# A change to a kernel

A Trainium2 kernel in raw Bass. Each change is traced through the code before it is run; then its result is given, and at the end why.

## The inputs

From the reference program:

~~~python
D_MODEL = 1024
BATCH = 1
SEQ = 512
DEPTH = 1
DEC_BATCH = 8
DEC_SEQ = 4
PAST_LEN = 256
PAGE_SIZE = 128
RET_HEADS = 4
RET_DK = 128
RET_DV = 128
RET_WIDTH = RET_HEADS * RET_DV
RET_CHUNK = 128
MOBA_HEADS = 8
MOBA_DH = 64
MOBA_WIDTH = MOBA_HEADS * MOBA_DH
MOBA_BLOCK = 256
MOBA_TOPK = 3
MOBA_QBLOCK = 128
N_GROUPS = 4
EXPERTS_PER_GROUP = 8
N_EXPERTS = N_GROUPS * EXPERTS_PER_GROUP
EXPERT_TOPK = 2
EXPERT_HIDDEN = 128
ALPHA = (2 * DEPTH) ** 0.25
BETA = (8 * DEPTH) ** -0.25
LN_EPS = 1e-5
W_IN = 4 * RET_WIDTH + 3 * MOBA_WIDTH + 2 * D_MODEL
kernel_name = "hybrid_retention_moba_hmoe_step"
F32 = jnp.float32
~~~

The reference program's inputs, by name, type and shape:

~~~text
x_prompt: float32 [1, 512, 1024]
x_sample: float32 [8, 4, 1024]
cache_k: float32 [1, 20, 128, 8, 64]
cache_v: float32 [1, 20, 128, 8, 64]
state_ret: float32 [1, 8, 4, 128, 128]
page_table: int32 [8, 2]
w_in: float32 [1, 1024, 5632]
b_merge: float32 [1, 2048]
gn_g: float32 [1, 512]
w_br_ret: float32 [1, 512, 1024]
w_br_moba: float32 [1, 512, 1024]
w_out: float32 [1, 1024, 1024]
ln1_g: float32 [1, 1024]
ln1_b: float32 [1, 1024]
w_router_group: float32 [1, 1024, 4]
b_router_group: float32 [1, 4]
w_router_expert: float32 [1, 4, 1024, 8]
b_router_expert: float32 [1, 4, 8]
w_exp_gate: float32 [1, 32, 1024, 128]
w_exp_up: float32 [1, 32, 1024, 128]
w_exp_down: float32 [1, 32, 128, 1024]
ln2_g: float32 [1, 1024]
ln2_b: float32 [1, 1024]
~~~

## The kernel

This version passes the check below. Parts that the changes do not touch are left out, as marked.

~~~python
from contextlib import ExitStack
import numpy as np
import concourse.bass as bass
from concourse import mybir
F32 = mybir.dt.float32
F32R = mybir.dt.float32r
I32 = mybir.dt.int32
U32 = mybir.dt.uint32
ALU = mybir.AluOpType
ACT = mybir.ActivationFunctionType
AX = mybir.AxisListType.X
P = 128
D = 1024
KD = D // P
NP, NS = 512, 32
T = NP + NS
HALF = T // 2
TT = NP // P + 1
# ... lines 19 to 21 left out
RH, MH, DH = 4, 8, 64
G = 512
NE, NG, EPG = 32, 4, 8
# ... lines 25 to 38 left out
MK, RK, RV, RG, MV, RQ, MQ = range(7)
# ... lines 40 to 45 left out
CO = {}
_o = 0
for _n, _w in _CW:
    CO[_n] = (_o, _w)
# ... lines 50 to 96 left out
class Chain:
    def __init__(self, eng, sem):
        self.eng, self.sem, self.n = eng, sem, 0
# ... lines 100 to 105 left out
    def link(self, ins):
        self.wait(self.mark(ins))
def hybrid_step(nc, xT_d, x_d, w_tiles, w_out_d, w_router, b_router, b_merge, gn_g, ln1_g, ln1_b, ln2_g, ln2_b,
# ... lines 109 to 111 left out
    with ExitStack() as ctx:
        def sb(name, shape, dt=F32):
            return ctx.enter_context(nc.sbuf_tensor(name, shape, dt))
        def sem(name):
            return ctx.enter_context(nc.semaphore(name))
        OM, TM = 0, 2560
        XT = TM + 5 * 2560
        FM = XT + KD * T
# ... lines 120 to 124 left out
        def under(pad, tensors):
            with ExitStack() as here:
                if pad:
                    here.enter_context(nc.sbuf_tensor(f"pad_{tensors[0][0]}", [P, pad], F32))
                return [here.enter_context(nc.sbuf_tensor(n, shape, F32R)) for n, shape in tensors]
        w_hi1, w_lo1 = under(0, [("w_hi1", [P, D]), ("w_lo1", [P, D])])
        o_r, = under(FM, [("o_parts", [P, 16, T])])
        M_LO, R_LO, M_HI, R_HI = 0, 4, 8, 12
# ... lines 133 to 135 left out
        def tile3(base, a, b, rows=P):
            return arena[0:rows, base:base + a * b].rearrange("p (a b) -> p a b", a=a)
# ... lines 138 to 141 left out
        rk_t, rv_t, rg_t, mv_t = (tm[:, g] for g in (RK, RV, RG, MV))
        x_tm = tile3(0, TT, D)
        def expert(s):
            if s >= 8:
                return (cst[:, P:P + EW], scratch[:, 2048:2048 + EW],
                        w_ring[:, :, :].rearrange("p a n -> p (a n)")[:, 0:EW])[s - 8]
            at = RING + (s + 5) % 8 * EW
            return arena[:, at:at + EW]
        xa_hi, xa_lo = under(0, [("xa_hi", [P, KD, T]), ("xa_lo", [P, KD, T])])
        oh_lo, oh_hi = under(0, [("slot_in_pair", [P, 2 * TT, P]), ("pair_of_slot", [P, 2 * TT, EVEN])])
        earlier, = under(6912, [("earlier", [P, 2 * P])])
        sel_t, = under(4096, [("selected", [P, TT, NE])])
        sel = sel_t[:]
        wo_late, m_hi = under(0, [("w_out_late", [P, 3, 2, D]), ("merged_hi", [P, 2, KD, P])])
        work = sb("work", [P, 2 * KD * T])
        def wo_part(k, lo):
            return wo_early[:, k, lo, :] if k < 5 else wo_late[:, k - 5, lo, :]
        def wo_raw(k):
            return arena[:, WO + (2 * k + 1) * D:WO + (2 * k + 2) * D] if k < 5 else work[:, (2 * k - 9) * D:(2 * k - 8) * D]
        merged = tile3(XT, KD, T)
        kv_s = tile3(XT, 4, 1024)
        rst = arena[:, XT + 4096:XT + 4352].rearrange("p (u v) -> p u v", u=2)
        xgT = work[:, 2048:4096].rearrange("p (u k t) -> p u k t", u=2, k=KD)
        yo = work[:, 4352:6400].rearrange("p (u n) -> p u n", u=2)
        sg = work[:, 6400:6656].rearrange("p (u n) -> p u n", u=2)
        hid = work[:, 6656:6912].rearrange("p (u n) -> p u n", u=2)
        hidT = work[:, 6912:7168].rearrange("p (u n) -> p u n", u=2)
        picked = arena[:, RING:RING + 8 * D].rearrange("p (t g n) -> p t g n", t=4, g=2)
# ... lines 170 to 181 stand in the diff
        sd = scratch[:, 2560:3584].rearrange("p (u n) -> p u n", u=2)
        past_st = cst[:, CO["room"][0]:CO["room"][0] + 6 * P].rearrange("p (u c v) -> p u c v", u=2, c=3)
        qbd = scratch[:, 3840:4864].rearrange("p (c q) -> p c q", c=4)
        qds = scratch[:, 4864:4992].rearrange("p (h q) -> p h q", h=RH)
        sds = scratch[:, 4992:5120].rearrange("p (h q) -> p h q", h=RH)
        st = tile3(TM, 16, P)
        om_s = arena[:, TM + 2048:TM + 2560]
        bt = w_ring[:, 2, :].rearrange("p (u n) -> p u n", u=2)
        vm = w_ring[:, 3, 0:512].rearrange("p (s v) -> p s v", s=4)
        qm = w_ring[:, 3, 512:1024].rearrange("p (s h q) -> p s h q", s=4, h=RH)
        spare = FM + 16 * T
        kd4, rv4, rg4, xs = (arena[:, spare + n * P:spare + (n + 1) * P] for n in range(4))
        pt_n = tile3(spare + 512, 3, P)
        oTs = tile3(spare + 896, 4, NS)
# ... lines 196 to 199 left out
        gng = arena[:, 2048:2048 + G]
# ... lines 201 to 203 left out
        x1T = w_ring[:, 3, :].rearrange("p (k t) -> p k t", k=KD)
# ... lines 205 to 210 left out
        gstat = sb("gstat", [P, RH * 4 + 1, 6])
        gmv = sb("gmv", [P, RH * 4 + 1, 2])
        gstd = sb("gstd", [P, RH * 4 + 1])
# ... lines 214 to 226 left out
        ps = ctx.enter_context(nc.psum_tensor("ps", [P, 8, 512], F32))
        def C(name, rows=P):
            o, w = CO[name]
            return cst[0:rows, o:o + w]
# ... lines 231 to 234 left out
        s_w = [sem(f"w_tile_loaded{j}") for j in range(4)]
# ... lines 236 to 252 left out
        s_hi = sem("weights_high_parts")
# ... lines 254 to 256 left out
        s_qs = sem("sample_queries_spread")
        s_qm = sem("sample_queries_masked")
        s_vm = sem("sample_values_masked")
        s_bt = sem("distance_biases_ready")
        s_ohm = sem("moba_high_parts")
        s_olo = sem("branch_low_parts")
        s_spl = sem("gate_and_branch_weights_split")
# ... lines 264 to 269 stand in the diff
        s_su = sem("scores_used")
        s_exp = sem("exp_done")
        s_pn = sem("sample_probs_ready")
        s_t = sem("probs_transposed")
        s_tu = sem("probs_copied")
        s_o = sem("products_ready")
        s_ou = sem("products_used")
        s_gst = sem("group_stats_ready")
        s_gsq = sem("group_std_ready")
        s_gn = sem("branch_rows_ready")
        s_ot = sem("branch_transposed")
        s_otc = sem("branch_copied")
# ... lines 282 to 333 left out
        s_yg = [sem(f"rows_loaded{t}") for t in range(TT)]
# ... lines 335 to 348 left out
        def moba(p):
            return [("S", ("moba", p, u, qb)) for qb in range(4) for u in range(2)] + [("B", (p + 1,))]
        def ret(h):
            return [("S", ("ret", h))] + O("rets", h)
        def turned(p):
            return [("T", ("moba", p, u, kb)) for u in range(2) for kb in range(4)]
        def O(*jb):
            return [("O", jb)]
        def inv(p):
            return [("R", ("moba", p, u)) for u in range(2)]
        def skv(g):
            return [("S", ("skv", g, h)) for h in range(RH)]
        ORDER = ([("S", ("inner",))] + moba(0) + [("S", ("samp", 0))] + O("cross", 0) + inv(0) + skv(0)
                 + [("R", ("samp", 0))] + turned(0)
                 + moba(1) + ret(0) + O("pv", 0) + inv(1) + [("T", ("samp", 0))] + O("reto", 0)
                 + ret(1) + O("sampv", 0) + turned(1) + O("sel", 0) + O("reto", 1)
# ... lines 365 to 371 stand in the diff
            return {jb: n for n, jb in enumerate([jb for k, jb in ORDER if k == kind])}
        S_IDX, T_IDX, O_IDX = places("S"), places("T"), places("O")
        nS, nT, nO = len(S_IDX), len(T_IDX), len(O_IDX)
        EXP_IDX = {jb: n for n, jb in enumerate([jb for k, jb in ORDER if k == "S" and jb[0] in ("moba", "samp")])}
        def used(jb):
            return S_IDX[jb] + 1
        def turns_done(jb):
            return T_IDX[jb] + 1
        def done(*jb):
            return O_IDX[jb] + 1
        def logit(u, qb):
            return lg_m[:, u, L_OFF[qb]:L_OFF[qb] + P * (qb + 1)]
        def probs_t(u, kb):
            return pt[:, u, KT_OFF[kb]:KT_OFF[kb] + NP - kb * P]
        def new_past(g):
            return (slice(0, NS), slice(NS, NS + PAST)) if g == 0 else (slice(PAST, PAST + NS), slice(0, PAST))
        def s_bank(jb):
            return S_IDX[jb] % 4
        def t_bank(n):
            return 4 + n % 2
        def o_bank(jb):
            return 6 + O_IDX[jb] % 2
        TILES = [("a", 0), ("b", 0), ("a", 1), ("b", 1)]
        for _n in range(KD):
# ... lines 396 to 401 stand in the diff
        def pair_slots(n):
            return 2 * n % SLOTS, (2 * n + 1) % SLOTS
        def wd(s, half):
            return expert(s)[:, 2 * D + half * 512:2 * D + (half + 1) * 512]
        @block.sync
        def _(sp):
# ... lines 408 to 424 left out
            for j in range(4):
                if j == 1:
                    sp.wait_ge(s_xT[XQ - 2], 16)
                sp.dma_start(w_ring[:, j, :], w_tile(j)).then_inc(s_w[j], 16)
            sp.dma_start(cst[:, P:NCONST], const_d[:, P:NCONST]).then_inc(s_cst, 16)
            def refill(i):
                for j in range(4):
                    sp.wait_ge(s_sp, 4 * i + j - 3)
                    sp.dma_start(w_ring[:, j, :], w_tile(4 * i + j)).then_inc(s_w[j], 16)
# ... lines 434 to 454 left out
            def store_states(g):
                sp.wait_ge(s_su, used(("skv", g, 3)))
                sp.dma_start(sto[:, 4 * g:4 * g + 4], st.rearrange("k (b h) v -> k b h v", b=4)).then_inc(s_sto, 16)
            rpv = ret_prompt.rearrange("d b h k v -> (d b h) k v")
            def store_head(h):
                sp.wait_ge(s_ou, done("rets", h))
                sp.dma_start(rpv[h], rst[:, h % 2]).then_inc(s_rst[h % 2], 16)
            def load_tile(m):
                kind, n = TILES[m]
                sp.dma_start(w_ring[:, m % 4, :], w_tile(TILE_AT[kind][n])).then_inc(s_w[m % 4], 16)
# ... lines 465 to 474 left out
            sp.wait_ge(s_s, used(("samp", 0)))
# ... lines 476 to 481 left out
            sp.wait_ge(s_o, done("sampv", 0))
            key_pages(1)
            store_head(2)
            sp.wait_ge(s_s, used(("samp", 1)))
# ... lines 486 to 488 left out
            sp.wait_ge(s_su, used(("moba", 3, 1, 3)))
# ... lines 490 to 493 left out
            for m in range(4, 3 * KD):
                sp.wait_ge(s_spl, m - 3)
                load_tile(m)
                if m == 12:
                    sp.wait_ge(s_otc, TT + 1)
# ... lines 499 to 501 left out
            sp.wait_ge(s_tile, M_OF[("b", KD - 1)] + 1)
            for k in range(5, KD):
                load_wo(k)
            sp.wait_ge(s_tile, 3 * KD)
            sp.wait_ge(s_sto, 32)
            sp.dma_start(x_tm[:, 0:4, :], x_d[0:NP].rearrange("(t p) n -> p t n", p=P)).then_inc(s_x, 16)
            sp.dma_start(x_tm[0:NS, 4, :], x_d[NP:T]).then_inc(s_x, 16)
# ... lines 509 to 512 left out
            def load_parts(s, rows):
                sp.dma_start(expert(s)[:, 0:GU], rows[:, 0:GU]).then_inc(s_e[s], 16)
                sp.dma_start(expert(s)[:, GU:EW], rows[:, GU:EW]).then_inc(s_ed[s], 16)
# ... lines 516 to 519 left out
            for t in range(TT):
                sp.wait_ge(s_x1, t + 1)
                rows = P if t < 4 else NS
                sp.dma_start(x1_d[t * P:t * P + rows], x_tm[0:rows, t, :]).then_inc(s_x1s, 16)
# ... lines 524 to 550 left out
            for u in range(2):
                sp.wait_ge(s_ys[u], 16 * PAIRS // 2)
            sp.wait_ge(s_ovd, nov + 1)
            for t in range(TT):
                r = P if t < 4 else NS
                both = rows_d[0:2 * T].rearrange("(c x) n -> c x n", c=2)[:, t * P:t * P + r]
                if t < 4:
# ... lines 558 to 564 stand in the diff
            sp.wait_ge(s_finl, 1)
            sp.dma_start(y_sample.rearrange("b l n -> (b l) n"), x_tm[0:NS, 4, :]).then_inc(s_out, 16)
            sp.wait_ge(s_sto, 32)
            sp.wait_ge(s_x1s, 16 * TT)
            for u in range(2):
                sp.wait_ge(s_rst[u], 32)
            sp.wait_ge(s_out, 16 * (2 + TT))
        @block.tensor
        def _(pe):
            mm = nc.tensor.matmul
            def tr(out, in_, rows):
                return nc.tensor.transpose(out, in_, ident[0:rows, 0:rows])
            def split_products(out, b, k_w, x_hi, x_lo, k_x, cols, start, stop):
                w = slice(k_w * P, (k_w + 1) * P)
                mm(out, w_hi[b][:, w], x_hi[:, k_x, cols], start=start, stop=False)
                mm(out, w_hi[b][:, w], x_lo[:, k_x, cols], start=False, stop=False)
                return mm(out, w_lo[b][:, w], x_hi[:, k_x, cols], start=False, stop=stop)
            def project_split(b, bank, half, x_hi, x_lo, first=False):
                for k in range(KD):
                    if first and k % (KD // XQ) == 0:
                        pe.wait_ge(s_xs, k // (KD // XQ) + 1)
                    m = split_products(ps[:, bank, 0:HALF], b, k, x_hi, x_lo, k,
                                       slice(half * HALF, (half + 1) * HALF), k == 0, k == KD - 1)
                return m
            pe.sem_inc(s_tr, 2)
            pe.sem_inc(s_gu, 1)
            def group(i, token_major):
                for j in range(4):
# ... lines 593 to 595 left out
                    project_split(j % 2, 2 * (j % 2), 0, xa_hi, xa_lo, first=j == 0 and token_major)
                    project_split(j % 2, 2 * (j % 2) + 1, 1, xa_hi, xa_lo).then_inc(s_proj, 1)
# ... lines 598 to 602 left out
            def turn(n, j):
# ... lines 604 to 609 left out
                tr(ps[0:NS, b + 1, 0:P], stage[:, j % 2, NP:T], P).then_inc(s_tr, 1)
# ... lines 611 to 618 left out
            def scores(jb):
                k = S_IDX[jb]
                b = s_bank(jb)
                if k >= 4:
                    pe.wait_ge(s_su, k - 3)
# ... lines 624 to 627 left out
                elif jb[0] == "moba":
                    _, p, u, qb = jb
                    rows = slice(u * DH, (u + 1) * DH)
                    m = mm(ps[:, b, 0:P * (qb + 1)], fm[rows, 4 * FM_OF[MQ] + p, qb * P:(qb + 1) * P],
                           fm[rows, 4 * FM_OF[MK] + p, 0:P * (qb + 1)], start=True, stop=True)
                elif jb[0] == "ret":
                    h = jb[1]
                    for c in range(4):
                        cols = slice(c * P, (c + 1) * P)
# ... lines 637 to 650 left out
                else:
                    _, g, h = jb
                    rows = slice(h * NS, (h + 1) * NS)
# ... lines 654 to 658 left out
                m.then_inc(s_s, 1)
            def turns(jb):
                n = T_IDX[jb]
                b = t_bank(n)
                if n >= 2:
                    pe.wait_ge(s_tu, n - 1)
# ... lines 665 to 670 left out
                else:
                    g = jb[1]
                    new, past = new_past(g)
                    pe.wait_ge(s_exp, EXP_IDX[("samp", g)] + 1)
# ... lines 675 to 678 left out
            def products(jb):
                k = O_IDX[jb]
                b = o_bank(jb)
                if k >= 2:
                    pe.wait_ge(s_ou, k - 1)
                if jb[0] == "pv":
                    p = jb[1]
                    for kb in range(4):
                        pe.wait_ge(s_tu, turns_done(("moba", p, 1, kb)))
# ... lines 688 to 690 left out
                elif jb[0] == "reto":
                    h = jb[1]
                    pe.wait_ge(s_su, used(("ret", h)))
                    pe.wait_ge(s_ou, done("rets", h))
                    for c in range(4):
                        cols = slice(c * P, (c + 1) * P)
# ... lines 697 to 700 left out
                elif jb[0] == "rets":
                    h = jb[1]
                    pe.wait_ge(s_kdec, 1)
                    for c in range(4):
                        m = mm(ps[:, b, c * P:(c + 1) * P], rk_t[:, c, h * P:(h + 1) * P], rv_t[:, c, h * P:(h + 1) * P],
                               start=True, stop=True)
                elif jb[0] == "cross":
                    g = jb[1]
                    if g == 0:
                        pe.wait_ge(s_su, used(("inner",)))
                        for h in range(RH):
                            mm(ps[h * NS:(h + 1) * NS, b, 0:P], sds[0:NS, h, :], rv_t[0:NS, 4, h * P:(h + 1) * P],
# ... lines 713 to 715 left out
                    for s in range(4):
                        for h in range(RH):
                            m = mm(ps[h * NS:(h + 1) * NS, b, 0:P], qm[:, s, h, :], st[:, 4 * s + h, :],
                                   start=g == 1 and s == 0, stop=s == 3, skip_group_check=True)
                elif jb[0] == "sampv":
                    g = jb[1]
                    pe.wait_ge(s_tu, turns_done(("samp", g)))
                    pe.wait_ge(s_vp, 128 * (g + 1))
                    for pg in range(NPG):
                        for s in range(4):
                            mm(ps[NS * s:NS * (s + 1), b, :], pt_n[:, pg, NS * s:NS * (s + 1)],
                               kv_s[:, s, pg * 512:(pg + 1) * 512], start=pg == 0, stop=False, skip_group_check=True)
                    m = mm(ps[:, b, :], pt_n[0:NS, 2, :], mv_t[0:NS, 4, :], start=False, stop=True, skip_group_check=True)
                else:
                    g = jb[1]
                    pe.wait_ge(s_ou, done("sampv", g))
                    for c in range(4):
                        m = mm(ps[:, b, c * 16:(c + 1) * 16], om_s[:, c * P:(c + 1) * P], C("fold"), start=True, stop=True)
                m.then_inc(s_o, 1)
# ... lines 735 to 747 stand in the diff
                elif kind == "T":
                    turns(jb)
                elif kind == "O":
# ... lines 751 to 769 stand in the diff
                if n == 0:
                    pe.wait_ge(s_olo, TT + 1)
                    pe.wait_ge(s_ou, nO)
                pe.wait_ge(s_cbu, n + 1)
                for br_, (hi, lo) in enumerate(((R_HI, R_LO), (M_HI, M_LO))):
                    for half in range(2):
                        cols = slice(half * HALF, (half + 1) * HALF)
# ... lines 777 to 787 stand in the diff
                    gate(m)
            def turn_x1(t):
                r = P if t < 4 else NS
                pe.wait_ge(*((s_x1, t + 1) if t < 4 else (s_xh, 1)))
                pe.wait_ge(s_x1c, t)
                for k in range(KD):
                    if t == 4 and k == 4:
                        pe.wait_ge(s_x1, t + 1)
                    m = tr(ps[:, 4 + k // 4, (k % 4) * P:(k % 4) * P + r], x_tm[0:r, t, k * P:(k + 1) * P], r)
                m.then_inc(s_x1t, 1)
            def router(t):
                r = P if t < 4 else NS
                pe.wait_ge(s_x1c, t + 1)
                for k in range(KD):
                    m = mm(ps[0:r, 6, t * 36:(t + 1) * 36], x1T[:, k, 0:r], wr[:, k, :],
# ... lines 803 to 807 left out
            for t in range(TT):
# ... lines 809 to 811 left out
                for half in range(2):
                    out, cols = ps[0:r if t < 4 else 2 * NS, 2 * (t % 2) + half, :], slice(half * 512, (half + 1) * 512)
                    for k in range(KD):
                        if t == 0 and half == 0:
                            if k == 0:
                                pe.wait_ge(s_ml, 1)
                            elif k == KD - 1:
# ... lines 819 to 830 left out
                        hi, lo = m_hi[:, t % 2, k, 0:r], m_lo[:, k, t * P:t * P + r]
# ... lines 832 to 879 left out
            def turn_hidden(n, u):
                pe.wait_ge(s_h, n + 2)
                tr(ps[:, 2 + u, 2 * P:3 * P], hid[:, u], P).then_inc(s_ht, 1)
# ... lines 883 to 906 left out
            with pe.If(nov > 0):
                with pe.Fori(0, nov) as i:
                    pe.wait_ge(s_ovg, 16 * (i + 1))
                    pe.wait_ge(s_xc, PAIRS + 1 + i)
                    for k in range(KD):
                        m = tr(ps[:, k // 4, (k % 4) * P:(k % 4 + 1) * P], xg[0][:, k * P:(k + 1) * P], P)
# ... lines 913 to 919 left out
            pe.wait_ge(s_yl, 1)
            pe.wait_ge(s_ye, PAIRS + nov + 2)
            for t in range(4):
                for half in range(2):
                    mm(ps[:, 2 * t + half, :], scaled_id, x_tm[:, t, half * 512:(half + 1) * 512], start=True, stop=True,
                       skip_group_check=True)
# ... lines 926 to 932 stand in the diff
                        m = mm(ps[0:NS, half, :], stack_s, x_tm[0:3 * NS, t, cols], start=True, stop=True)
                        continue
                    for g in range(2):
                        m = mm(ps[g * CAP:(g + 1) * CAP, 2 * t + half, :], dg[:, g, t], picked[:, t, g, cols],
                               start=False, stop=True, skip_group_check=True)
                m.then_inc(s_fz, 1)
        @block.scalar
        def _(act):
            A = nc.scalar.activation
# ... lines 942 to 951 left out
            def to_stage(i, copied):
                for j in range(4):
# ... lines 954 to 958 left out
                    A(stage[:, j % 2].rearrange("p (h c) -> p h c", h=2), ps[:, 2 * (j % 2):2 * (j % 2) + 2, 0:HALF],
                      ACT.Identity).then_inc(s_pev, 1)
# ... lines 961 to 967 left out
            A(rg_t[0:NS, 4, :], rg_t[0:NS, 4, :], ACT.Silu).then_inc(s_sig, 1)
            act.wait_ge(s_pev, 2 + 4 * MQ)
            for j in range(4):
                act.wait_ge(s_proj, 4 * MQ + j + 1)
                A(fm[:, 4 * FM_OF[MQ] + j, :].rearrange("p (h c) -> p h c", h=2),
                  ps[:, 2 * (j % 2):2 * (j % 2) + 2, 0:HALF], ACT.Identity, scale=DH ** -0.5).then_inc(s_pev, 1)
            act.wait_ge(s_par, 64)
            act.wait_ge(s_cst, 16)
            def biases(p):
                if p == 0:
                    act.wait_ge(s_sp, 27)
                else:
                    act.wait_ge(s_su, used(("moba", p - 1, 1, 3)))
                for u in range(2):
                    m = A(bt[:, u], C("dist"), ACT.Identity, scale=SLOPES[2 * p + u])
                m.then_inc(s_bt, 1)
            def probs(jb):
                act.wait_ge(s_su, used(jb))
                if jb[0] == "moba":
                    _, p, u, qb = jb
                    l, at = logit(u, qb), 4 * u + qb
                    A(l, l, ACT.Exp, bias=nmax[:, at:at + 1], scale=-1.0, accum_out=ssum[:, at:at + 1]).then_inc(s_exp, 1)
                else:
                    A(lg_s[:], lg_s[:], ACT.Exp, bias=nmax_s, scale=-1.0, accum_out=ssum_s).then_inc(s_exp, 1)
            def copy_probs(jb):
                act.wait_ge(s_t, turns_done(jb))
                b = t_bank(T_IDX[jb])
                if jb[0] == "moba":
                    _, p, u, kb = jb
                    if p > 0:
                        act.wait_ge(s_o, done("pv", p - 1))
                    A(probs_t(u, kb), ps[:, b, 0:NP - kb * P], ACT.Identity).then_inc(s_tu, 1)
                else:
                    if jb[1] > 0:
# ... lines 1002 to 1007 stand in the diff
                    probs(jb)
                elif kind == "B" and jb[0] < 4:
                    biases(jb[0])
                elif kind == "T":
                    copy_probs(jb)
                elif kind == "O" and jb[0] == "pv":
                    act.wait_ge(s_o, O_IDX[jb] + 1)
                    A(o_r[:, M_HI + jb[1], 0:NP], ps[:, o_bank(jb), :], ACT.Identity).then_inc(s_ohm, 1)
                elif kind == "O" and jb == ("sel", 1):
                    act.wait_ge(s_ou, done("sel", 1))
                    act.wait_ge(s_qs, 1)
                    A(o_r[:, M_HI:M_HI + 4, NP:T], oTs, ACT.Identity).then_inc(s_otc, 1)
# ... lines 1020 to 1025 stand in the diff
                act.wait_ge(s_tile, m + 1)
                if n >= 2:
# ... lines 1028 to 1042 stand in the diff
            def merged_high(t, k0=0, k1=KD):
                r = P if t < 4 else NS
                if t >= 2:
                    act.wait_ge(s_y, t - 1)
                A(m_hi[:, t % 2, k0:k1, 0:r], merged[:, k0:k1, t * P:t * P + r], ACT.Identity).then_inc(s_mh, 1)
            for m in range(1, 3 * KD):
                if TILES[m][0] != "r":
                    gate_values(m)
# ... lines 1051 to 1059 left out
            def std(n, r):
                act.wait_ge(s_var, n + 1)
                A(lsd[0:r, n:n + 1], lmv[0:r, n % 2, 1:2], ACT.Sqrt, bias=C("eps", r)).then_inc(s_std, 1)
            for t in range(TT):
# ... lines 1064 to 1069 left out
                for q in range(2):
                    m = A(x1T[:, 4 * q:4 * q + 4, 0:r],
                          ps[:, 4 + q, :].rearrange("p (c n) -> p c n", c=4)[:, :, 0:r], ACT.Identity)
                m.then_inc(s_x1c, 1)
            A(earlier[:], cst[:, CO["before"][0]:CO["before"][0] + 2 * P], ACT.Identity).then_inc(s_tri, 1)
            act.wait_ge(s_gexp_i, 1)
            A(dgl, dgl, ACT.Exp).then_inc(s_gexp, 1)
            act.wait_ge(s_gexp_i, 2)
            A(dm, dm, ACT.Exp).then_inc(s_gexp, 1)
# ... lines 1079 to 1085 left out
            def silu(n, u):
                act.wait_ge(s_gu, n + 2)
                A(sg[:, u], ps[:, 2 + u, 0:P], ACT.Silu).then_inc(s_sl, 1)
            def copy_hidden(n, u):
                act.wait_ge(s_ht, n + 1)
                A(hidT[:, u], ps[:, 2 + u, 2 * P:3 * P], ACT.Identity).then_inc(s_hc, 1)
# ... lines 1092 to 1101 left out
            A(yo[:, 1, 512:1024], ps[:, 7, :], ACT.Identity).then_inc(s_yl, 1)
# ... lines 1103 to 1109 left out
            for t in range(TT):
                std(TT + t, P if t < 4 else NS)
                if t < 4:
                    act.wait_ge(s_cen, t + 1)
                    act.wait_ge(s_rs, t + 1)
                    A(x_tm[:, t, :], x_tm[:, t, :], ACT.Identity, scale=lsd[:, TT + t:TT + t + 1]).then_inc(s_nrm, 1)
        @block.gpsimd
        def _(pool):
            pv = nc.gpsimd
            ch = Chain(pool, pool_c)
# ... lines 1120 to 1140 left out
            pv.tensor_tensor(rg_t[0:NS, 4, :], rg_t[0:NS, 4, :], gng[0:NS], ALU.mult).then_inc(s_rg, 1)
# ... lines 1142 to 1164 left out
            pool.wait_ge(s_o, done("cross", 0))
            pool.wait_ge(s_s, used(("skv", 0, 3)))
# ... lines 1167 to 1169 left out
            def gather(dst, at, done):
                pv.indirect_dma_start(dst, None, x1_d, bass.IndirectOffsetOnAxis(at.bitcast(U32), 0),
                                      bounds_check=T - 1, oob_is_err=False).then_inc(done, 16)
            def scatter(at, src, done):
                pv.indirect_dma_start(rows_d, bass.IndirectOffsetOnAxis(at.bitcast(U32), 0), src, None,
                                      bounds_check=ROWS - 1, oob_is_err=False).then_inc(done, 16)
# ... lines 1176 to 1192 left out
            with pool.If(nov > 0):
                with pool.Fori(0, nov) as i:
# ... lines 1195 to 1198 left out
                    pv.tensor_tensor(idle[:], C("eps"), C("eps"), ALU.add).then_inc(s_idle, 1)
# ... lines 1200 to 1202 left out
                    pv.tensor_tensor(idle[:], C("eps"), C("eps"), ALU.add).then_inc(s_idle, 1)
# ... lines 1204 to 1206 left out
                    pv.tensor_tensor(idle[:], C("eps"), C("eps"), ALU.add).then_inc(s_ovd, 1)
            for t in range(TT - 1):
                pool.wait_ge(s_nrm, t + 1)
                pv.tensor_tensor(x_tm[:, t, :], x_tm[:, t, :], ln_b, ALU.add).then_inc(s_fin, 1)
        @block.vector
        def _(dve):
            v = nc.vector
            ch = Chain(dve, dve_c)
# ... lines 1215 to 1219 left out
            def split_weights(b, j, loaded, split_before, done):
                dve.wait_ge(s_w[j], loaded)
                v.tensor_copy(w_hi[b][:], w_ring[:, j, :]).then_inc(s_hi, 1)
                dve.wait_ge(s_hi, split_before + 1)
                v.tensor_tensor(w_lo[b][:], w_ring[:, j, :], w_hi[b][:].bitcast(F32), ALU.subtract).then_inc(done, 1)
# ... lines 1225 to 1242 left out
            for n in range(20, 26):
                dve.wait_ge(s_proj, n + 1)
                split_weights(n % 2, (n + 2) % 4, 16 * ((n + 2) // 4 + 1), n + 2, s_sp)
                if n < 24:
# ... lines 1247 to 1254 left out
                    v.tensor_copy(q[:, NP:T], ps[:, b + 1, NP - HALF:HALF]).then_inc(s_pev, 1)
            dve.wait_ge(s_kst, 32)
            dve.wait_ge(s_rg, 1)
            def scores(jb):
                bank = s_bank(jb)
                dve.wait_ge(s_s, used(jb))
# ... lines 1261 to 1263 left out
                elif jb[0] == "moba":
                    _, p, u, qb = jb
# ... lines 1266 to 1271 left out
                elif jb[0] == "samp":
                    g = jb[1]
                    if g > 0:
                        dve.wait_ge(s_t, turns_done(("samp", 0)))
                    m = v.tensor_tensor_reduce(lg_s[:], ps[:, bank, 0:NS + PAST], C("sbias")[:, NS * g:NS * g + NS + PAST],
                                               -1.0, BIG, ALU.add, ALU.min, nmax_s)
                elif jb[0] == "ret":
                    h = jb[1]
                    if h >= 2:
                        dve.wait_ge(s_o, done("reto", h - 2))
                    m = v.tensor_tensor(sd[:, h % 2].rearrange("p (c n) -> p c n", c=4),
                                        ps[:, bank, :].rearrange("p (c n) -> p c n", c=4),
                                        C("cmask").rearrange("p (h n) -> p h n", h=RH)[:, h:h + 1, :]
                                        .to_broadcast([P, 4, P]), ALU.mult)
                else:
                    _, g, h = jb
                    dve.wait_ge(s_o, done("cross", g))
                    s_ = st.rearrange("p (b h) v -> p b h v", b=4)[:, :, h, :]
                    m = v.scalar_tensor_tensor(s_, s_, float(GAMMAS[h] ** SL),
                                               ps[:, bank, :].rearrange("p (b v) -> p b v", b=4), ALU.mult, ALU.add)
                m.then_inc(s_su, 1)
            def invert(jb):
                if jb[0] == "moba":
                    _, p, u = jb
                    dve.wait_ge(s_exp, EXP_IDX[("moba", p, u, 3)] + 1)
                    ch.link(v.reciprocal(ssum[:, 4 * u:4 * u + 4], ssum[:, 4 * u:4 * u + 4]))
                    for qb in range(4):
                        l = logit(u, qb)
                        v.tensor_scalar(l, l, ssum[:, 4 * u + qb:4 * u + qb + 1], None, ALU.mult).then_inc(s_pn, 1)
                else:
                    dve.wait_ge(s_exp, EXP_IDX[jb] + 1)
                    ch.link(v.reciprocal(ssum_s, ssum_s))
            def products(jb):
                bank = o_bank(jb)
                dve.wait_ge(s_o, O_IDX[jb] + 1)
                if jb[0] == "pv":
                    p = jb[1]
                    dve.wait_ge(s_ohm, p + 1)
                    m = v.tensor_tensor(o_r[:, M_LO + p, 0:NP], ps[:, bank, :], o_r[:, M_HI + p, 0:NP].bitcast(F32),
# ... lines 1311 to 1318 stand in the diff
                    if h >= 2:
                        dve.wait_ge(s_rst[h % 2], 16)
                        dve.wait_ge(s_o, done("reto", h - 2))
                    state = past_st[:, h % 2]
                    ch.link(v.tensor_copy(state[:, 0], ps[:, bank, 0:P]))
                    for c in range(1, 4):
                        m = v.scalar_tensor_tensor(state[:, c] if c < 3 else rst[:, h % 2], state[:, c - 1],
                                                   float(GAMMAS[h] ** P), ps[:, bank, c * P:(c + 1) * P],
                                                   ALU.mult, ALU.add)
                        if c < 3:
                            ch.link(m)
                elif jb[0] == "cross":
                    if jb[1] == 0:
                        m = v.tensor_copy(xs, ps[:, bank, 0:P])
                    else:
                        m = v.tensor_tensor(xs, xs, ps[:, bank, 0:P], ALU.add)
                elif jb[0] == "sampv":
                    if jb[1] > 0:
                        dve.wait_ge(s_o, done("sel", 0))
                    m = v.scalar_tensor_tensor(om_s.rearrange("p (h d) -> p h d", h=MH),
                                               ps[:, bank, :].rearrange("p (h d) -> p h d", h=MH), ssum_s,
                                               C("own").unsqueeze(2).to_broadcast([P, MH, DH]), ALU.mult, ALU.mult)
                else:
                    g = jb[1]
                    m = v.tensor_copy(oTs[:, :, 16 * g:16 * (g + 1)], ps[:, bank, 0:64].rearrange("p (c q) -> p c q", c=4))
                m.then_inc(s_ou, 1)
                if jb[0] == "reto":
                    dve.wait_ge(s_ou, done(*jb))
                    for qb in range(4):
                        m = v.bn_aggr(gmv[:, 4 * jb[1] + qb, :], gstat[:, 4 * jb[1] + qb, :])
                    if jb[1] == RH - 1:
                        m.then_inc(s_gst, 1)
                elif jb == ("cross", 1):
                    dve.wait_ge(s_ou, done(*jb))
                    ch.link(v.bn_stats(gstat[:, 4 * RH, :], xs))
                    v.bn_aggr(gmv[:, 4 * RH, :], gstat[:, 4 * RH, :])
# ... lines 1355 to 1380 stand in the diff
                elif kind == "R":
                    invert(jb)
                elif kind == "O":
                    products(jb)
                elif (kind, jb) == ("N", ("rows",)):
# ... lines 1386 to 1404 stand in the diff
                mg = merged[:, n, :].rearrange("p (h c) -> p h c", h=2)
                tb = t_b.rearrange("p (h c) -> p h c", h=2)
                g = gate_s[:, n % 2].rearrange("p m (h c) -> p m h c", h=2)
                dve.wait_ge(s_mg, n + 2)
                v.tensor_tensor(mg, g[:, 0], ps[:, 4:6, 0:HALF], ALU.mult)
                v.tensor_tensor(tb, g[:, 1], ps[:, 6:8, 0:HALF], ALU.mult).then_inc(s_cbu, 1)
                dve.wait_ge(s_cbu, n + 2)
                v.tensor_tensor(mg, mg, tb, ALU.add).then_inc(s_mg, 1)
            def wo_low(k):
                dve.wait_ge(s_woh, k + 1)
                v.tensor_tensor(wo_part(k, 1), wo_raw(k), wo_part(k, 0).bitcast(F32), ALU.subtract).then_inc(s_wol, 1)
            def merged_low(t, n, k0=0, k1=KD):
                cols = slice(t * P, t * P + (P if t < 4 else NS))
                dve.wait_ge(s_mh, n)
                low = m_lo[:, k0:k1, cols] if t < 4 else m_hi[:, t % 2, :, NS:2 * NS]
                v.tensor_tensor(low, merged[:, k0:k1, cols],
                                m_hi[:, t % 2, k0:k1, 0:P if t < 4 else NS].bitcast(F32), ALU.subtract).then_inc(s_ml, 1)
            for m in range(3, 3 * KD):
                split_tile(m)
# ... lines 1424 to 1434 left out
            def row_stats(n, z, r):
                for q in range(2):
                    m = v.bn_stats(lst[0:r, n % 2, q, :], z[:, q * 512:(q + 1) * 512])
                ch.link(m)
# ... lines 1439 to 1444 left out
            for t in range(TT):
                r = P if t < 4 else NS
                z = x_tm[0:r, t, :]
                for q in range(2):
                    cols = slice(q * 512, (q + 1) * 512)
# ... lines 1450 to 1517 left out
            tt_(dgl, gl, bc(gmax, NG), ALU.subtract).then_inc(s_gexp_i, 1)
# ... lines 1519 to 1525 left out
            tt_(dm, m2, m1, ALU.subtract).then_inc(s_gexp_i, 1)
# ... lines 1527 to 1531 left out
            tt_(sel, s1.rearrange(flat), s2.rearrange(flat), ALU.add).then_inc(s_msk, 1)
# ... lines 1533 to 1555 left out
            both = tmp(160, 2, TT * NE)
# ... lines 1557 to 1648 left out
            def centre(t):
# ... lines 1650 to 1652 left out
                for q in range(2):
                    cols = slice(q * 512, (q + 1) * 512)
# ... lines 1655 to 1668 left out
def kernel(x_prompt, x_sample, cache_k, cache_v, state_ret, page_table, w_in, b_merge, gn_g, w_br_ret, w_br_moba,
# ... lines 1670 to 1685 left out
    both = np.stack([second, branch], 1).reshape(2 * KD, P, D)
# ... lines 1687 to 1720 left out
~~~

## The check

Each version is built for the chip and then run in the instruction-level simulator with its race detector on. The run must end, and the outputs must be finite and agree with the reference within bounds. A version can fail by a data race, a semaphore race, a deadlock, NaN or inf, wrong values, a read of memory that it has not written, or a refusal by the build. The simulator fills memory that was never written with NaN and refuses most reads of bytes that still belong to an earlier tile.

## Change 1, to the kernel above

~~~diff
--- before.py
+++ after.py
@@ -170,12 +170,14 @@
         dg = work[:, 8192:8704].rearrange("p (g t n) -> p g t n", g=2, t=4)
         w_ring = sb("w_ring", [P, 4, D])
         xg = [work[:, 0:1024], work[:, 1024:2048], w_ring[:, 3, :], work[:, 7168:8192]]
+        w_hi2, w_lo2 = under(CO["cmask"][0], [("w_hi2", [P, D]), ("w_lo2", [P, D])])
+        assert CO["cmask"][0] + 2 * D <= CO["sdecay"][0]
         cst = sb("cst", [P, NCONST])
         wr = sb("wr", [P, KD, NG + NE])
         br = sb("br", [P, NG + NE])
         bm = sb("bm", [P, 16])
         w_hi0, w_lo0 = under(3072, [("w_hi0", [P, D]), ("w_lo0", [P, D])])
-        w_hi, w_lo = [w_hi0, w_hi1], [w_lo0, w_lo1]
+        w_hi, w_lo = [w_hi0, w_hi1, w_hi2], [w_lo0, w_lo1, w_lo2]
         scratch = sb("scratch", [P, 5120])
         small = sb("small", [P, 2, 9])
         lg_m = scratch[:, 0:2560].rearrange("p (u n) -> p u n", u=2)
@@ -264,6 +266,9 @@
         s_tile = sem("gate_and_branch_tiles_done")
         s_sig = sem("rg_silu")
         s_rg = sem("rg_gated")
+        s_rr = sem("retention_rows_copied")
+        s_gnm = sem("group_means_scaled")
+        s_nr = sem("retention_rows_scaled")
         dve_c = sem("dve_chain")
         pool_c = sem("pool_chain")
         s_s = sem("scores_ready")
@@ -365,7 +370,8 @@
                  + moba(2) + ret(2) + O("pv", 1) + [("S", ("samp", 1))] + inv(2) + O("cross", 1)
                  + O("reto", 2) + ret(3) + [("R", ("samp", 1))] + turned(2) + skv(1) + O("reto", 3)
                  + moba(3) + O("pv", 2) + [("T", ("samp", 1)), ("N", ("std",)), ("W", (0,))] + inv(3) + O("sampv", 1)
-                 + [("N", ("rows",))] + turned(3) + O("sel", 1) + [("G", (0,))] + O("pv", 3))
+                 + turned(3) + [("N", ("rows",)), ("W", (1,))] + O("sel", 1) + [("G", (0,))]
+                 + [("X", (t,)) for t in range(TT)] + O("pv", 3) + [("G", (1,))])
         KT_OFF = [0, 512, 896, 1152]
         L_OFF = [0, 128, 384, 768]
         def places(kind):
@@ -396,6 +402,10 @@
             TILES += [("r", _n)] + ([("a", _n + 2), ("b", _n + 2)] if _n + 2 < KD else [])
         TILE_AT = {"a": [28 + n for n in range(KD)], "b": [36 + 2 * n for n in range(KD)],
                    "r": [37 + 2 * n for n in range(KD)]}
+        def w_buf(m):
+            return 2 if m == 1 else m % 2
+        def x_bank(t):
+            return (4, 5, 2, 3, 6 + (O_IDX[("pv", 3)] + 1) % 2)[t]
         M_OF = {tile: m for m, tile in enumerate(TILES)}
         def wgu(s, k):
             return expert(s)[:, 2 * k * P:2 * (k + 1) * P]
@@ -558,7 +568,7 @@
                     for g in range(2):
                         sp.dma_start(picked[:, t, g], both[:, g * CAP:(g + 1) * CAP]).then_inc(s_yg[t], 16)
                 else:
-                    sp.dma_start(x_tm[NS:3 * NS, t, :], both).then_inc(s_yg[t], 32)
+                    sp.dma_start(x_tm[NS:3 * NS, t, :], both).then_inc(s_yg[t], 16)
             for t in range(4):
                 sp.wait_ge(s_fin, t + 1)
                 sp.dma_start(y_prompt[0, t * P:(t + 1) * P, :], x_tm[:, t, :]).then_inc(s_out, 16)
@@ -735,13 +745,30 @@
             def gate(m):
                 kind, n = TILES[m]
                 pe.wait_ge(s_spl, m + 1)
-                if m < 2:
+                if m == 0:
                     pe.wait_ge(s_su, nS)
+                elif m == 1:
+                    pe.wait_ge(s_olo, TT)
                 else:
                     pe.wait_ge(s_cgs, 2 * n - 1 if kind == "a" else 2 * n)
                 b = 0 if kind == "a" else 2
-                project_split(m % 2, b, 0, xa_hi, xa_lo)
-                project_split(m % 2, b + 1, 1, xa_hi, xa_lo).then_inc(s_tile, 1)
+                project_split(w_buf(m), b, 0, xa_hi, xa_lo)
+                project_split(w_buf(m), b + 1, 1, xa_hi, xa_lo).then_inc(s_tile, 1)
+            def turn_rows(t):
+                pe.wait_ge(s_gn, t + 1)
+                if t < 2:
+                    pe.wait_ge(s_tu, nT)
+                elif t < 4:
+                    pe.wait_ge(s_su, nS)
+                else:
+                    pe.wait_ge(s_ou, done("sel", 1))
+                b = x_bank(t)
+                if t < 4:
+                    for c in range(4):
+                        m = tr(ps[:, b, c * P:(c + 1) * P], rg_t[:, t, c * P:(c + 1) * P], P)
+                else:
+                    m = tr(ps[:, b, 0:P], xs, P)
+                m.then_inc(s_ot, 1)
             for kind, jb in ORDER:
                 if kind == "S":
                     scores(jb)
@@ -751,19 +778,8 @@
                     products(jb)
                 elif kind == "G":
                     gate(jb[0])
-            for t in range(TT):
-                pe.wait_ge(s_gn, t + 1)
-                if t < 2:
-                    pe.wait_ge(s_tu, nT)
-                else:
-                    pe.wait_ge(s_olo, t - 1 if t < 4 else 4)
-                b = t_bank(nT + t)
-                if t < 4:
-                    for c in range(4):
-                        m = tr(ps[:, b, c * P:(c + 1) * P], rg_t[:, t, c * P:(c + 1) * P], P)
-                else:
-                    m = tr(ps[:, b, 0:P], xs, P)
-                m.then_inc(s_ot, 1)
+                elif kind == "X":
+                    turn_rows(jb[0])
             def branches(m):
                 n = TILES[m][1]
                 pe.wait_ge(s_spl, m + 1)
@@ -777,11 +793,11 @@
                         for k in range(4):
                             w = slice((4 * br_ + k) * P, (4 * br_ + k + 1) * P)
                             out = ps[:, 4 + 2 * br_ + half, 0:HALF]
-                            mm(out, w_hi[m % 2][:, w], o_r[:, hi + k, cols], start=k == 0, stop=False)
-                            mm(out, w_hi[m % 2][:, w], o_r[:, lo + k, cols], start=False, stop=False)
-                            x = mm(out, w_lo[m % 2][:, w], o_r[:, hi + k, cols], start=False, stop=k == 3)
+                            mm(out, w_hi[w_buf(m)][:, w], o_r[:, hi + k, cols], start=k == 0, stop=False)
+                            mm(out, w_hi[w_buf(m)][:, w], o_r[:, lo + k, cols], start=False, stop=False)
+                            x = mm(out, w_lo[w_buf(m)][:, w], o_r[:, hi + k, cols], start=False, stop=k == 3)
                 x.then_inc(s_tile, 1)
-            for m in range(1, 3 * KD):
+            for m in range(2, 3 * KD):
                 if TILES[m][0] == "r":
                     branches(m)
                 else:
@@ -926,7 +942,7 @@
             for t in range(TT):
                 if t == 4:
                     pe.wait_ge(s_cen, 1)
-                pe.wait_ge(s_yg[t], 32)
+                pe.wait_ge(s_yg[t], 32 if t < 4 else 16)
                 for half in range(2):
                     cols = slice(half * 512, (half + 1) * 512)
                     if t == 4:
@@ -1002,6 +1018,25 @@
                         act.wait_ge(s_o, done("sampv", 0))
                     A(pt_n[:, 0:2, :].rearrange("p k q -> p (k q)"), ps[:, b, 0:2 * P], ACT.Identity)
                     A(pt_n[0:NS, 2, :], ps[0:NS, b, 2 * P:3 * P], ACT.Identity).then_inc(s_tu, 1)
+            def high_parts(m):
+                act.wait_ge(s_o, max(done("reto", 3), done("cross", 1)))
+                act.wait_ge(s_s, used(("samp", 1)))
+                act.wait_ge(s_w[m % 4], 16 * (8 + m // 4))
+                A(w_hi[w_buf(m)][:], w_ring[:, m % 4, :], ACT.Identity).then_inc(s_hi, 1)
+            def scaled_rows():
+                act.wait_ge(s_gnm, 1)
+                for t in range(4):
+                    for h in range(RH):
+                        o = rk_t[:, t, h * P:(h + 1) * P]
+                        n = 4 * h + t
+                        m = A(o, o, ACT.Identity, scale=gstd[:, n:n + 1], bias=gmv[:, n, 0:1])
+                    m.then_inc(s_nr, 1)
+            def turned_rows(t):
+                act.wait_ge(s_ot, t + 1)
+                cols = slice(t * P, (t + 1) * P) if t < 4 else slice(NP, T)
+                r = P if t < 4 else NS
+                A(o_r[:, R_HI:R_HI + 4, cols], ps[:, x_bank(t), 0:4 * r].rearrange("p (c n) -> p c n", c=4), ACT.Identity
+                  ).then_inc(s_otc, 1)
             biases(0)
             for kind, jb in ORDER:
                 if kind == "S" and jb[0] in ("moba", "samp"):
@@ -1020,6 +1055,17 @@
                 elif (kind, jb) == ("N", ("std",)):
                     act.wait_ge(s_gst, 1)
                     A(gstd[:], gmv[:, :, 1], ACT.Sqrt, bias=C("eps")).then_inc(s_gsq, 1)
+                elif kind == "W":
+                    high_parts(jb[0])
+                elif kind == "X":
+                    turned_rows(jb[0])
+                elif (kind, jb) == ("N", ("rows",)):
+                    scaled_rows()
+                elif kind == "O" and jb[0] == "reto":
+                    h = jb[1]
+                    act.wait_ge(s_o, done(*jb))
+                    A(rk_t[:, 0:4, h * P:(h + 1) * P], ps[:, o_bank(jb), :].rearrange("p (t n) -> p t n", t=4), ACT.Identity
+                      ).then_inc(s_rr, 1)
             def gate_values(m):
                 kind, n = TILES[m]
                 u = 0 if kind == "a" else 1
@@ -1028,15 +1074,7 @@
                     act.wait_ge(s_mg, 2 + n - 1)
                 A(gate_s[:, n % 2, u].rearrange("p (h c) -> p h c", h=2), ps[:, 2 * u:2 * u + 2, 0:HALF], ACT.Sigmoid,
                   bias=bm[:, 8 * u + n:8 * u + n + 1]).then_inc(s_cgs, 1)
-            for t in range(TT):
-                act.wait_ge(s_ot, t + 1)
-                b = t_bank(nT + t)
-                cols = slice(t * P, (t + 1) * P) if t < 4 else slice(NP, T)
-                r = P if t < 4 else NS
-                A(o_r[:, R_HI:R_HI + 4, cols], ps[:, b, 0:4 * r].rearrange("p (c n) -> p c n", c=4), ACT.Identity
-                  ).then_inc(s_otc, 1)
-                if t == 0:
-                    gate_values(0)
+            gate_values(0)
             def wo_high(k):
                 act.wait_ge(s_wo[k], 16)
                 A(wo_part(k, 0), wo_raw(k), ACT.Identity).then_inc(s_woh, 1)
@@ -1311,8 +1349,9 @@
                                         ALU.subtract)
                 elif jb[0] == "reto":
                     h = jb[1]
-                    v.tensor_copy(rk_t[:, 0:4, h * P:(h + 1) * P], ps[:, bank, :].rearrange("p (t n) -> p t n", t=4))
                     for qb in range(4):
+                        if qb == 3:
+                            dve.wait_ge(s_rr, h + 1)
                         m = v.bn_stats(gstat[:, 4 * h + qb, :], ps[:, bank, qb * P:(qb + 1) * P])
                 elif jb[0] == "rets":
                     h = jb[1]
@@ -1355,26 +1394,32 @@
             def norm_rows():
                 dve.wait_ge(s_gsq, 1)
                 ch.link(v.reciprocal(gstd[:], gstd[:]))
+                v.scalar_tensor_tensor(gmv[:, 0:4 * RH, 0], gmv[:, 0:4 * RH, 0], -1.0, gstd[:, 0:4 * RH], ALU.mult, ALU.mult
+                                       ).then_inc(s_gnm, 1)
                 dve.wait_ge(s_mv, 16 * 12)
                 for t in range(4):
-                    for h in range(RH):
-                        o = rk_t[:, t, h * P:(h + 1) * P]
-                        n = 4 * h + t
-                        m = v.tensor_scalar(o, o, gmv[:, n, 0:1], gstd[:, n:n + 1], ALU.subtract, ALU.mult)
-                    ch.link(m)
+                    dve.wait_ge(s_nr, t + 1)
                     v.tensor_tensor(rg_t[:, t, :], rg_t[:, t, :], rk_t[:, t, :], ALU.mult).then_inc(s_gn, 1)
                 n = 4 * RH
                 ch.link(v.tensor_scalar(xs, xs, gmv[:, n, 0:1], gstd[:, n:n + 1], ALU.subtract, ALU.mult))
                 v.tensor_tensor(xs, xs, rg4, ALU.mult).then_inc(s_gn, 1)
             def split_tile(m):
-                if m == 0:
-                    dve.wait_ge(s_o, max(done("reto", 3), done("cross", 1)))
-                    dve.wait_ge(s_s, used(("samp", 1)))
-                elif m == 1:
+                if m < 2:
+                    dve.wait_ge(s_hi, 28 + m + 1)
+                    v.tensor_tensor(w_lo[w_buf(m)][:], w_ring[:, m % 4, :], w_hi[w_buf(m)][:].bitcast(F32), ALU.subtract
+                                    ).then_inc(s_spl, 1)
+                    return
+                if m == 3:
                     dve.wait_ge(s_o, done("pv", 3))
                 else:
                     dve.wait_ge(s_tile, m - 1)
-                split_weights(m % 2, m % 4, 16 * (8 + m // 4), 28 + m, s_spl)
+                split_weights(w_buf(m), m % 4, 16 * (8 + m // 4), 28 + m, s_spl)
+            def turned_rows(t):
+                r = P if t < 4 else NS
+                cols = slice(t * P, (t + 1) * P) if t < 4 else slice(NP, T)
+                dve.wait_ge(s_otc, t + 2)
+                v.tensor_tensor(o_r[:, R_LO:R_LO + 4, cols], ps[:, x_bank(t), 0:4 * r].rearrange("p (c n) -> p c n", c=4),
+                                o_r[:, R_HI:R_HI + 4, cols].bitcast(F32), ALU.subtract).then_inc(s_olo, 1)
             for kind, jb in ORDER:
                 if kind == "S":
                     scores(jb)
@@ -1386,19 +1431,12 @@
                     norm_rows()
                 elif kind == "W":
                     split_tile(jb[0])
-            split_tile(1)
-            for t in range(TT):
-                r = P if t < 4 else NS
-                b = t_bank(nT + t)
-                cols = slice(t * P, (t + 1) * P) if t < 4 else slice(NP, T)
-                if t == 2:
-                    dve.wait_ge(s_otc, 1)
-                    v.tensor_tensor(o_r[:, M_LO:M_LO + 4, NP:T], oTs, o_r[:, M_HI:M_HI + 4, NP:T].bitcast(F32),
-                                    ALU.subtract).then_inc(s_olo, 1)
-                    split_tile(2)
-                dve.wait_ge(s_otc, t + 2)
-                v.tensor_tensor(o_r[:, R_LO:R_LO + 4, cols], ps[:, b, 0:4 * r].rearrange("p (c n) -> p c n", c=4),
-                                o_r[:, R_HI:R_HI + 4, cols].bitcast(F32), ALU.subtract).then_inc(s_olo, 1)
+                elif kind == "X":
+                    turned_rows(jb[0])
+            split_tile(2)
+            dve.wait_ge(s_otc, 1)
+            v.tensor_tensor(o_r[:, M_LO:M_LO + 4, NP:T], oTs, o_r[:, M_HI:M_HI + 4, NP:T].bitcast(F32), ALU.subtract
+                            ).then_inc(s_olo, 1)
             def merge(n):
                 dve.wait_ge(s_cgs, 2 * n + 2)
                 dve.wait_ge(s_tile, M_OF[("r", n)] + 1)
~~~

### Trace

1. Inventory, in the diff's order.
- `w_hi2`/`w_lo2` are laid under `cst` from `CO["cmask"]`, 2048 words, with an assert against `sdecay`.
- `s_rr`, `s_gnm` and `s_nr` are new semaphores.
- ORDER moves `("N",("rows",))` after `turned(3)` and adds W(1), X(0..4) and G(1).
- `w_buf` and `x_bank` are new index functions.
- The last `s_yg` DMA increments by 16 instead of 32, and the PE wait follows.
- PE: `gate` waits change, `turn_rows` moves into ORDER, `branches` uses `w_buf`, and the loop starts at 2.
- ACT gains `high_parts`, `scaled_rows`, `turned_rows` and the reto copy. The old tail loop goes, leaving `gate_values(0)`.
- DVE: the reto copy goes, `norm_rows` makes a scaled mean, `split_tile` has new branches, `turned_rows` moves, and the sample M_LO split comes last.

2. Placement of `w_hi2`. `under(pad, …)` allocates pad plus two [P, 1024] tensors, frees them, then `cst` takes the same base. The tensors cover words cmask..cmask+2047, and the assert keeps them below `sdecay`. Which constants share that range is in left-out lines. DVE reads of `cmask`, `sbias` and `own` come in ret 3, samp 1 and sampv 1. ACT writes `w_hi2` at W(1), after `act.wait_ge(s_gnm, 1)`, and DVE raises `s_gnm` after sampv 1 in its own order. `dist` is read earlier on ACT itself. `past_st` is last used by reto 3, for which `high_parts` waits (`done("reto", 3)`). `C("fold")` is read by PE at sel 1, possibly after W(1); whether it lies in the range is not printed.

3. Can the expert load into `cst[:, P:P+EW]` overtake gate(1)? The `load_parts` definition stands after `sp.wait_ge(s_tile, 3 * KD)` on the same sequencer. Tile 1 is finished by then.

4. `w_hi0`/`w_lo0` cover scratch 3072:5120. The overlaid items are `sd` u=1 (read by reto 3), `qbd` (read by samp scores) and `qds`/`sds` (cross). `high_parts(0)` waits for `max(done("reto", 3), done("cross", 1))` and `used(("samp", 1))`. DVE writes `w_lo0` only after `s_hi` 29, which inherits those waits.

5. Counting `s_hi`. Projection splits reach 28. ACT adds 29 (W0) and 30 (W1); DVE waits 28+m+1 = 29, then 30. `split_tile(2)` increments to 31 and waits 31; m=3 gives 32. ACT's first increment follows reto 3, hence all projection waits, and DVE's 31st follows its wait for 30. No increment can stand in for another.

6. Buffers by tile.
- m=0 uses buffer 0 and m=1 uses buffer 2.
- m=2 uses buffer 0 after `s_tile` 1.
- m=3 uses buffer 1 after pv 3, the guard that tile 1 had before.
- m=4 uses buffer 0 after `s_tile` 3, so tile 2 is done. m=5 uses buffer 1 after 4, so tile 3 is done. m=23 waits 22, so tile 21 is done.
- Reload of ring slot 0 waits `s_spl` 1, which follows both readers.

7. PSUM banks of X.
- t=0,1: banks 4,5 after `s_tu` nT, so all turns are copied.
- t=2,3: banks 2,3 after `s_su` nS; gate(0) holds banks 0,1.
- t=4: with k = O_IDX of pv 3, bank 6+(k+1)%2 is sel 1's bank, freed by `done("sel", 1)`. pv 3 takes the other.
- gate(1) writes banks 2,3 after `s_olo` 5, when all five low parts have been read. `branches(0)` takes 4..7 after `s_olo` 6 and `s_ou` nO.
- `gate(2)` waits `s_cgs` 1 for banks 0,1, and `gate(3)` waits 2 for banks 2,3.

8. `s_otc`: sel 1 gives 1, then X(t) gives t+2, up to 6. DVE waits t+2 and sync waits TT+1 = 6. The final M_LO split raises `s_olo` to 6. `o_r` R parts overlie `fm`, but ACT writes after `s_ot`, which PE raises after every score in its order.

9. Deadlock around the new cross waits?
- DVE reto h waits `s_rr` h+1. ACT before reto 0 needs only moba 1, biases(2), pv 0 and T samp 0, all earlier in ORDER.
- W(0): ACT needs `s_gst` from DVE reto 3, already past.
- N rows: DVE takes `s_gsq`, raises `s_gnm`, then waits `s_nr`. ACT reaches `scaled_rows` after `turned(3)`, which needs inv 3, earlier on DVE.
- W(1): ACT waits `s_w[1]`. The load of tile 1 is in left-out lines; the printed sync waits up to `used(("moba", 3, 1, 3))` are all for work earlier in ORDER.
- PE X(0) waits `s_gn` 1 with sel 1 and G(0) issued. pv 3 and G(1) follow with nothing in X depending on them.
Every edge points back in ORDER.

10. Arithmetic of the rows. DVE forms −mean·rstd in `gmv[:, 0:16, 0]`, after the linked reciprocal. ACT computes rstd·x + (−mean·rstd), with n = 4h+t on both sides. Index 16, for `xs`, keeps its mean. Scale and bias are [P,1] SBUF operands, legal on ScalarE. The STT operands are both [P,16].

11. reto copy on ACT. It writes `rk_t[:, 0:4, h]` after `s_o`, and PE's rets h read precedes reto h. The `s_rr` waits, through `s_gst`, `s_gsq` and `s_gnm`, order these writes before `scaled_rows`. DVE multiplies row t after `s_nr` t+1.

12. Same bank, two readers? ACT copies the whole `o_bank(reto h)` after `s_o`. DVE runs `bn_stats` for qb 0, 1 and 2 on that bank after the same `s_o`, and waits `s_rr` only at qb 3. Nothing separates these reads. The Trainium skill's PSUM page says such read pairs in one bank and quadrant also collide on silicon. The check is the simulator's race detector, and two reads change no data. The wait at qb 3 makes `s_ou` cover ACT's read, so PE's next write to the bank is ordered. Whether the detector counts read pairs as a bank conflict is not shown; this is the real exposure.

13. `s_yg[4]`: one DMA raises 16 and PE waits 16. Tiles 0..3 still get two DMAs and 32. Consistent, unless a left-out waiter on `s_yg[4]` kept 32; none is printed.

14. Weighing. No certain fault follows from the printed lines. The first possible failure is the ACT/DVE read pair of step 12 if the detector counts reads, then a constant such as `fold` under `w_hi2`. The riskiest new write, `w_hi2` over `cmask`, is ordered by `act.wait_ge(s_gnm, 1)` and the reto 3 wait. The forecast is a pass.

Verdict before the run: it passes the check (chance of passing: 71 in 100).

### Result

The version failed with a data race.

~~~text
PsumBankConflict: PSUM bank conflict (core 0): DVE READ(ps) and the earlier Activation READ(ps) both use PSUM bank 7, partitions 0-31, and nothing orders them: the earlier instruction is Activation instruction #71 and engine DVE is only synchronized with Activation instructions through #68.
Prior Instruction I-4337 : ACT Activation wait:S[products_ready]>=4 out=[dt.float32@arena_set+5120:[[29696, 128], [512, 4], [1, 128]]] in=[dt.float32@ps_set+3584:[[4096, 128], [1, 512]], 0, 1, 0] func=ActivationFunctionType.Identity  update:S[retention_rows_copied]++1
Current Instruction I-5328 : DVE BNStats wait:S[products_ready]>=4 out=[dt.float32@gstat_set:[[102, 128], [1, 6]]] in=[dt.float32@ps_set+3584:[[4096, 128], [1, 128]]] 
~~~

## Trying a fix

Step 12 found it: DVE `bn_stats` (I-5328) and the ACT copy (I-4337) read PSUM bank 7 after the same `products_ready` >= 4. DVE is synchronized with Activation only through #68; the copy is #71. The `s_rr` wait must precede `qb` 0, not 3.

~~~diff
--- before.py
+++ after.py
@@ -1350,7 +1350,6 @@
                 elif jb[0] == "reto":
                     h = jb[1]
+                    dve.wait_ge(s_rr, h + 1)
                     for qb in range(4):
-                        if qb == 3:
-                            dve.wait_ge(s_rr, h + 1)
                         m = v.bn_stats(gstat[:, 4 * h + qb, :], ps[:, bank, qb * P:(qb + 1) * P])
                 elif jb[0] == "rets":
~~~

All four `bn_stats` reads now follow ACT's copy of the same bank, for each of the four heads. The wait has the same count and stays in the same product, so no new cycle arises, because ACT's copy needs only `s_o` and earlier work. The other shared reads among the steps of ORDER, in `pv` and `turned_rows`, already wait on `s_ohm` and `s_otc`. What remains is a hidden fault later on, likely a constant such as `fold` under `w_hi2`. A pass is favoured. Chance of passing: 83 in 100.

The patched version passed the check.

The pass confirms that ordering the copy before `bn_stats` clears the conflict; the patched version was not run on a chip. It cures the fault and keeps the copy on ACT. It gives up the overlap of that copy with the first three `bn_stats`, which was itself the conflict. "The `s_rr` wait must precede `qb` 0" is too strong: DVE could also read first, with ACT's copy waiting for it.

## Why change 1 failed

The rule is that two engines must not access one PSUM bank and quadrant unordered, read against read included. The check applies it, and the Trainium skill's page "PSUM — Partial Sum Buffer" states it. Before the change, the copy and all four `bn_stats` stood on DVE, so one engine made all these reads. On a chip such ScalarE and VectorE reads were measured to raise `PSUM_COLLISION` (status 1004), mostly with wrong data.

The trace in hindsight. Step 12 found the exact pair and then let it go. It wrote "two reads change no data" and "Whether the detector counts read pairs as a bank conflict is not shown". It had just cited the page on read collisions, yet treated that as a matter for silicon only. The same page measures wrong data for colliding readers, so the first phrase does not make the pair safe on a chip: the reads need not change the bank to return wrong values. The result counts the PSUM bank conflict as a data race, and the rule concerns access, not change of data.

Step 14's "No certain fault follows from the printed lines" is therefore wrong, since the printed code leaves the pair without any order. Its secondary worry, `fold` lying under `w_hi2`, is untouched in the patched version, which passed, so the check found no fault there.

To carry over. When a copy out of a PSUM bank moves to another engine while the first engine still reads that bank, check that a wait orders the copy against every remaining read, not only the last. Two unordered reads of one bank and quadrant by ScalarE and VectorE count as a conflict.
